# A change to a kernel

A Trainium2 kernel in raw Bass for eight cores. Each change is traced through the code before it is run; then its result is given, and at the end why.

## The inputs

From the reference program:

~~~python
D_MODEL = 1024
BATCH = 4
SEQ = 4096
DEPTH = 1
N_META = 16
CONV_WIDTH = D_MODEL
CONV_KERNEL = 31
POOL_WIDTH = D_MODEL
POOL_WINDOWS = (2, 4, 8, 16)
N_POOL_GROUPS = len(POOL_WINDOWS)
POOL_GROUP_DIM = POOL_WIDTH // N_POOL_GROUPS
N_BRANCHES = 2
D_FF = int(math.ceil(8 * D_MODEL / 3 / 256) * 256)
D_IN = 2 * CONV_WIDTH + POOL_WIDTH + N_BRANCHES * D_MODEL
RMS_EPS = 1e-6
LN_EPS = 1e-5
kernel_name = "hybrid_conv_pool_gated_encoder_block"
def setup_inputs(seed: int = 0) -> dict:
    key = jax.random.key(seed)
    ks = jax.random.split(key, 24)
    f32 = jnp.float32
    L, D = DEPTH, D_MODEL
    def nrm(k, shape, fan_in):
        return jax.random.normal(k, shape, f32) * (fan_in ** -0.5)
    def gain(k, shape):
        return 1.0 + 0.05 * jax.random.normal(k, shape, f32)
    return {
        "x": jax.random.normal(ks[0], (BATCH, SEQ, D), f32),
        "meta_tokens": jax.random.normal(ks[1], (N_META, D), f32),
        "g_mix": gain(ks[2], (L, D)),
        "w_in": nrm(ks[3], (L, D, D_IN), D),
        "b_gate": 0.02 * jax.random.normal(ks[4], (L, N_BRANCHES * D), f32),
        "w_dw": nrm(ks[5], (L, CONV_KERNEL, CONV_WIDTH), CONV_KERNEL),
        "b_dw": 0.02 * jax.random.normal(ks[6], (L, CONV_WIDTH), f32),
        "ln_g": gain(ks[7], (L, CONV_WIDTH)),
        "ln_b": 0.02 * jax.random.normal(ks[8], (L, CONV_WIDTH), f32),
        "w_conv_out": nrm(ks[9], (L, CONV_WIDTH, D), CONV_WIDTH),
        "w_pool": nrm(ks[10], (L, N_POOL_GROUPS, POOL_GROUP_DIM, POOL_GROUP_DIM), POOL_GROUP_DIM),
        "pool_scale": gain(ks[11], (L, POOL_WIDTH)),
        "w_pool_out": nrm(ks[12], (L, POOL_WIDTH, D), POOL_WIDTH),
        "w_o": nrm(ks[13], (L, D, D), D),
        "g_ffn": gain(ks[14], (L, D)),
        "w_ffn_gate": nrm(ks[15], (L, D, D_FF), D),
        "w_ffn_up": nrm(ks[16], (L, D, D_FF), D),
        "w_ffn_down": nrm(ks[17], (L, D_FF, D), D_FF),
        "g_final": gain(ks[18], (D,)),
    }
~~~

## The kernel

This version passes the check below. Parts that the changes do not touch are left out, as marked.

~~~python
import collections
import numpy as np
import concourse.bass as bass
import concourse.mybir as mybir
from concourse.bass_utils import run_bass_kernel_spmd
F32 = mybir.dt.float32
BF16 = mybir.dt.bfloat16
ALU = mybir.AluOpType
AF = mybir.ActivationFunctionType
D = 1024
KC = 8
SEQ = 4096
BATCH = 4
NMETA = 16
DFF = 2816
NFC = DFF // 128
NCORES = 8
TOK = 2048
TT = 512
NB = TOK // TT
HALO = 15
NPC = 5
PW = 416
EXT = NPC * PW
HE = EXT // 2
HP = PW // 2
NG = 16
KW = 31
WINS = (2, 4, 8, 16)
RMS_EPS = 1e-6
LN_EPS = 1e-5
NSLOT = 9
NZT = 21
PIECES = ((0, 256), (256, 256), (512, 256), (768, 416), (1184, 448), (1632, 448))
NX = len(PIECES)
RW = TOK // 2 + 12
RWP = 1040
HALVES = ((0, 1024), (1024, 1024))
S_W = 1040
FD_PARTS = ((0, 0, TT), (1, 0, TT), (2, 0, TT), (3, 0, 256), (3, 256, 256))
(PC_BGA, PC_BGB, PC_PSC, PC_GMIX, PC_GFFN, PC_GFIN) = range(0, 48, 8)
PC_BDW, PC_LNG, PC_LNB = 48, 64, 80
PC_COLS = 96
START = """q00 q01 q03 q02 a00 a01 a02 a03 S0 q11 n00 q10 n01 a10 q12 q13 a11 a12 t00 a13 t02 S1 t01 q23 n10 t03
# ... lines 45 to 48 left out
REACH = {0: (HALO // 2 - 1, PIECES[0][1]), NX - 1: (0, HALO + TOK + 7 - PIECES[-1][0])}
def window_steps(c):
    return max(1, WINS[c // 2].bit_length() - 1 + (WINS[c // 2] > 2))
def rix(g):
    return g % 2 + (4 if g // 2 == KC - 1 else 2 * (g // 2 % 2))
class Plan:
# ... lines 55 to 68 left out
    def put(self, *name):
        self.order.append(name)
    def pump(self, n):
        for _ in range(n):
            if self.bg:
                self.step(self.bg.popleft())
# ... lines 75 to 106 left out
    def load(self, n=1):
        for _ in range(n):
            if self.nld < len(self.weights):
                self.put("ld", self.nld)
                self.nld += 1
    def release(self, *names):
        for n in names:
            self.freed.append(n)
            self.load()
# ... lines 116 to 150 left out
    def windows_done(self, c):
        while ("w", c, 1, window_steps(c) - 1) in self.bg:
            self.step(self.bg.popleft())
    def vg(self, c):
        for p in range(NPC):
            self.put("vg", c, p)
            if p == 2:
                self.put("ao", c, 0)
            self.pump(1)
        self.put("ao", c, 1)
        self.release(f"gate{c}", f"val{c}")
    def conv(self, c):
        self.windows_done(c)
        for g in (2 * c, 2 * c + 1):
            for h in range(2):
                self.put("cv", g, h)
            self.put("acc", g)
            self.pump(1)
            if g + 4 < NG:
                self.put("cw", g + 4)
    def ztile(self, key):
        i, by = self.zfree.popleft()
        self.z[key] = i
        self.zfrom[key] = by
        return i
# ... lines 176 to 188 left out
        self.ztile("po3")
# ... lines 190 to 249 left out
    def gate(self, n, c, b):
        self.ztile((n, c, b))
        self.put(n, c, b)
    def pooled(self, c, b):
        while not self.zfree:
            self.pump(1)
        self.gate("B", c, b)
        self.put("P", c, b)
        self.pump(1)
    def merge(self, c, b):
        self.put("C", c, b)
        for n in "AB":
            self.zfree.append((self.z[n, c, b], ("C", c, b)))
    def fold(self, g):
        for ki in range(2):
            for h in range(2):
                self.put("fold", g, ki, h)
        if g == 1:
            self.zfree.append((self.z["po3"], ("fold", 1, 1, 1)))
            self.release("wpl1", "po2")
        else:
            self.release(f"wpl{g}", f"po{2 * g}", f"po{2 * g + 1}")
        self.pump(2)
    def stage_ffn(self):
# ... lines 274 to 301 left out
                self.put("wfd", j - 2)
        for b in range(3):
            self.put("h2", b)
        for n in range(len(FD_PARTS)):
            for c in range(KC):
                self.put("fd", n, c)
                if c == 1 and n > 0:
                    self.put("sp", n - 1)
                if c == (4 if n == 4 else 3) and n > 0:
                    self.put("on", n - 1)
                    if n == 1:
                        self.put("h2", 3)
        self.put("sp", 4)
        self.put("on", 4)
    def tiles_of(self, name):
        k = name[0]
        if k == "t":
            return [(name, [f"pool{name[2]}"])]
        if k == "vg":
            return [(("gt",) + name[1:], [f"gate{name[1]}"]), (("vl",) + name[1:], [f"val{name[1]}"])]
        if k in "AB":
            return [(name, [f"g{k}{name[1]}"])]
        if k == "C":
            return [(name, [f"co{name[1]}"])]
        if k == "fold":
            g = name[1]
            return [(name, [f"wpl{g}", f"po{2 * g}", f"po{2 * g + 1}"])]
        if k == "lnst":
            return [(("lm", name[1]), []), (("lq", name[1]), [])]
        if k == "wo":
            return [(name, [f"wo{name[2]}"])]
        if k == "gu":
            return [(("fg",) + name[1:], [f"fg{name[1]}"]), (("fu",) + name[1:], [f"fu{name[1]}"])]
        if k in ("S", "cv", "P", "rs", "fd", "sp"):
            return [(name, [])]
        return []
    def count(self):
        self.nth = {}
        kinds = collections.Counter()
        self.tile, self.bank, self.before, self.final = {}, {}, {}, {}
        had = {}
        ring = 0
        for name in self.order:
            kinds[name[0]] += 1
            self.nth[name] = kinds[name[0]]
            for key, weights in self.tiles_of(name):
                self.tile[key] = len(self.tile) + 1
                for w in weights:
                    self.final[w] = self.tile[key]
                if key[0] in ("S", "rs", "sp") or key in (("lm", 0), ("lq", 0)):
                    continue
                self.bank[key] = ring % 6
                self.before[key] = had.get(ring % 6)
                had[ring % 6] = key
                ring += 1
        self.slot, self.loads = {}, {}
        used = collections.Counter()
        where = list(range(NSLOT)) + [None] * len(self.weights)
        for n, w in enumerate(self.weights):
            s = n if n < NSLOT else self.slot[self.freed[n - NSLOT]]
            used[s] += 1
            self.slot[w] = s
            self.loads[w] = 16 * used[s]
class Queue:
    def __init__(self, engine):
        self.engine = engine
        self.passed = {}
    def wait_ge(self, sem, value):
        if value > self.passed.get(id(sem), 0):
            self.passed[id(sem)] = value
            self.engine.wait_ge(sem, value)
def build_nc():
    nc = bass.Bass("TRN2", target_bir_lowering=False)
    plan = Plan()
    nth, tile, z = plan.nth, plan.tile, plan.z
    def din(name, shape, dt=F32):
        return nc.dram_tensor(name, list(shape), dt, kind="ExternalInput")
# ... lines 379 to 389 left out
    ic_d = din("invc", [128, 32])
    cw_d = din("cw", [NG, 128, 512])
    pm_d = din("pmask", [128, 128])
    out_d = nc.dram_tensor("out", [NB, 128, KC * TT], F32, kind="ExternalOutput")
    r_d = nc.dram_tensor("rd", [2 * NB, TT], F32, kind="Internal")
    h1_d = nc.dram_tensor("h1d", [NB, 128, KC * TT], F32, kind="Internal")
    a_d = nc.dram_tensor("ad", [KC, 128, 2, HE], BF16, kind="Internal")
    top = nc.sbuf_top
    cur = [(nc.sbuf_base + 63) // 64 * 64]
    def at(name, shape, dt, off):
        t = nc.alloc_sbuf_tensor_at(name, list(shape), dt, offset=off)
        assert off + int(np.prod(shape[1:])) * mybir.dt.size(dt) <= top, (name, off, top)
        return t
    def reserve(nbytes):
        off = cur[0]
        cur[0] += (nbytes + 63) // 64 * 64
        assert cur[0] <= top, (cur[0], top)
        return off
    def alloc(name, shape, dt):
        return at(name, shape, dt, reserve(int(np.prod(shape[1:])) * mybir.dt.size(dt)))
    pc = alloc("pc_s", [128, PC_COLS], F32)
    ones = alloc("ones_s", [128, 128], F32)
    invc = alloc("invc_s", [128, 32], F32)
# ... lines 413 to 417 left out
    oB = reserve(KC * EXT * 4)
# ... lines 419 to 421 left out
    oZ = reserve(NZT * 2048)
# ... lines 423 to 435 left out
    pmask = at("pmask_s", [128, 128], F32, oW + 8192)
# ... lines 437 to 448 left out
    po3 = at("po3t", [128, 1024], BF16, oZ + z["po3"] * 2048)
    h1b = [at(f"h1b{i}", [128, KC, TT], F32, o) for i, o in enumerate((oM, oM + 16384, oZ + 16384, oW))]
    sq1 = [at(f"sq1_{i}", [128, TT], F32, oZ + i * 2048) for i in range(3)]
    ac1 = [at(f"ac1_{i}", [128, TT], F32, oZ + 6144 + i * 2048) for i in range(2)]
    sgf = [at(f"sgf{i}", [128, TT], F32, oZ + 10240 + i * 2048) for i in range(3)]
    vT = at("vT", [128, KC, TOK], BF16, oA)
    foff = [oM + i * 4096 for i in range(8)] + [oW + i * 4096 for i in range(4)] + \
           [oB + i * 4096 for i in range(10)]
    fT = [at(f"fT{j}", [128, TOK], BF16, foff[j]) for j in range(NFC)]
    FDB = NFC * 128 * 2
    fdoff = [oB + 40960 + i * FDB for i in range(4)] + [oZ + 16384 + i * FDB for i in range(4)]
    rq = [at(f"rq{i}", [128, 128], F32, oZ + 38912 + i * 512) for i in range(2)]
    rb = at("rb", [128, TT], F32, oZ + 38912 + 1024)
    wfd = [at(f"wfd{c}", [128, NFC, 128], BF16, fdoff[c]) for c in range(KC)]
    h2b = [at(f"h2b{i}", [128, KC, TT], F32, o) for i, o in enumerate((oA, oA + 16384, oS))]
    ps = [nc.alloc_psum_tensor(f"ps{i}", [128, 512], F32) for i in range(8)]
    sem = nc.alloc_semaphore
    d_x = [sem(f"d_x{i}") for i in range(NX)]
    d_pc, d_invc, d_pmask, d_po3, d_out = (sem(f"d_{n}") for n in ("pc", "invc", "pmask", "po3", "out"))
    d_slot = [sem(f"d_slot{i}") for i in range(NSLOT)]
    d_cw = [sem(f"d_cw{i}") for i in range(4)]
    d_ad = [sem(f"d_ad{i}") for i in range(4)]
# ... lines 471 to 473 left out
    d_h1 = [sem(f"d_h1{b}") for b in range(NB)]
    d_fd = [sem(f"d_fd{c}") for c in range(KC)]
    d_h2 = [sem(f"d_h2{i}") for i in range(3)]
    d_r = [sem("d_rstore"), sem("d_rload")]
    t_done = sem("t_done")
    a_sqx, a_rstd, a_psb, a_sg, a_conv, a_tanh, a_ln, a_silu, a_weff, a_sqh, a_rsh, a_gate, a_sqo, a_rso, a_take = (
        sem(f"a_{n}") for n in ("sqx", "rstd", "psb", "sg", "conv", "tanh", "ln", "silu", "weff", "sqh", "rsh", "gate",
                                "sqo", "rso", "take"))
    v_const, v_sqx, v_u, v_hb, v_win, v_a, v_acc, v_ln, v_weff, v_pool, v_merge, v_h1, v_v, v_f, v_h2, v_sumo, v_out = (
        sem(f"v_{n}") for n in ("const", "sqx", "u", "hb", "win", "a", "acc", "ln", "weff", "pool", "merge", "h1", "v",
                                "f", "h2", "sumo", "out"))
    g_sub, g_wps, g_sumh = (sem(f"g_{n}") for n in ("sub", "wps", "sumh"))
    e_rms, e_ln = eps[:, 0:1], eps[:, 1:2]
    def pcc(col, c):
        return pc[:, col + c:col + c + 1]
    def par(ap):
        return ap.rearrange("p (e x) -> p e x", e=2)
    def alt(ap):
        return ap.rearrange("p (x e) -> p e x", e=2)
    def w(name, k):
        return (po3 if name == "po3" else slot[plan.slot[name]])[:, k * 128:(k + 1) * 128]
    def wps(g, km):
        return slot[plan.slot[f"wpl{g}"]][:, km * 512:km * 512 + 256]
    def bank(key):
        if key in (("lm", 0), ("lq", 0)):
            return ps[6 if key[0] == "lm" else 7]
        return ps[plan.bank[key]]
    def normed(p, i):
        return 4 * nth["n", p, i // 4] - 3 + i % 4
    def full(p):
        return 4 * max(nth["n", p, 0], nth["n", p, 1])
    def adds_x(p, i):
        return nth["a", p, i] + sum(1 for q in (("q", 0, 2), ("q", 0, 3)) if plan.order.index(q) < plan.order.index(("a", p, i)))
    def squares_x(p, h):
        return nth["q", p, h] - sum(1 for q in (("q", 0, 2), ("q", 0, 3)) if plan.order.index(q) < plan.order.index(("q", p, h)))
    def reach(p):
        lo, hi = REACH.get(p, (0, PIECES[p][1]))
        return lo, hi, hi - lo
    W_AT = {}
# ... lines 513 to 516 left out
    def windows(c):
        return W_AT["w", c, 1, window_steps(c) - 1]
    def ln_at(h, g):
        n = 4
        for t in plan.order:
            if t[0] == "ln":
                n += (2 if t == ("ln", 1, 0) else 0) + (1 if t[2] in far(t[1]) else 2)
                if t == ("ln", h, g):
                    return n
    def far(h):
        return [g for g in range(NG) if (g % 3 if h else g % 2)]
    LN_ALL = max(ln_at(1, g) for g in range(NG))
    def sumh(b, c):
        return 7 * b + c
    def sumo(n, c):
        return 7 * n + c
    def acc_at(g, h, s):
        return 2 * g - 1 + s if g < NG - 2 else 2 * (NG - 3) + 4 * (g - NG + 2) + 2 * h + s + 1
    ACC_ALL = acc_at(NG - 1, 1, 1)
# ... lines 536 to 560 left out
            return v_f, nth[("gu",) + key[1:]]
        if k == "fd":
            return v_h2, nth[key]
    TANH = {}
    for t in plan.order:
        if t[0] in "AB":
            TANH[t] = len(TANH) + 1
    def z_free(key):
        by = plan.zfrom[key]
        if by is None:
            return v_acc, ACC_ALL
        if by[0] == "C":
            return v_merge, 2 * nth[by]
        if by[0] == "ln":
            return v_ln, ln_at(1, NG - 1) if by[1] else ln_at(0, NG - 1)
        if by[0] == "lncopy":
            return v_ln, ln_at(0, NG - 1) + 2
        return t_done, tile[by]
    def u_cols(b):
        x0 = (HALO + b % 2) // 2 + (b // 2) * TT
        return lambda k: uT[:, k, 1 - b % 2, x0:x0 + TT]
    def tensor(e):
        q = Queue(e)
        def empty(key):
            if plan.before[key] is not None:
                s, v = freed(plan.before[key])
                q.wait_ge(s, v)
        def loaded(name):
            if name == "po3":
                q.wait_ge(d_po3, 16)
            else:
                q.wait_ge(d_slot[plan.slot[name]], plan.loads[name])
        def chain(out, pairs):
            for i, (lhsT, rhs) in enumerate(pairs):
                m = e.matmul(out, lhsT=lhsT, rhs=rhs, start=i == 0, stop=i == len(pairs) - 1)
            m.then_inc(t_done, 1)
        def chain_of(out, pair):
            for i in range(KC):
                lhsT, rhs = pair(i)
                m = e.matmul(out, lhsT=lhsT, rhs=rhs, start=i == 0, stop=i == KC - 1)
            m.then_inc(t_done, 1)
        for t in plan.order:
# ... lines 603 to 616 left out
                def pair(i):
                    q.wait_ge(v_u, normed(p, i))
                    return w(f"pool{c}", i), uT[:, i, :, (o + lo) // 2:(o + hi) // 2]
# ... lines 620 to 649 left out
                def pair(i):
                    q.wait_ge(a_weff if c < 4 else v_weff, i + 1)
                    return weff[:, i, c * 128:(c + 1) * 128], mT[:, i, b % 2, (b // 2) * TT:(b // 2 + 1) * TT]
# ... lines 653 to 657 left out
                def pair(i):
                    q.wait_ge(d_rg[b // 2][i], 32)
                    return w(f"co{c}", i), actT[i][b]
# ... lines 661 to 683 left out
                def pair(i):
                    q.wait_ge(v_merge, 2 * nth["C", i, b])
                    return w(f"wo{c}", i), mrg[i][b]
# ... lines 687 to 693 left out
            elif k == "gu":
                _, j, b = t
                tok = slice(b * TT, (b + 1) * TT)
                for key, name in ((("fg", j, b), f"fg{j}"), (("fu", j, b), f"fu{j}")):
                    loaded(name)
                    empty(key)
                    def pair(i):
                        q.wait_ge(v_v, KC * b + i + 1)
                        return w(name, i), vT[:, i, tok]
                    chain_of(bank(key)[:], pair)
            elif k == "fd":
                _, n, c = t
                b, o, m = FD_PARTS[n]
                q.wait_ge(d_fd[c], 16)
                q.wait_ge(v_f, nth["gu", NFC - 1, b])
                empty(t)
                chain(bank(t)[:, 0:m], [(wfd[c][:, j, :], fT[j][:, b * TT + o:b * TT + o + m]) for j in range(NFC)])
            elif k == "sp":
                n = t[1]
                m = FD_PARTS[n][2]
                if n < 4:
                    q.wait_ge(v_sumo, sumo(n, 7))
                    q.wait_ge(a_rso, max(2 * n - 1, 0))
                    for j in range(4):
                        i = e.matmul(ps[6][32 * j:32 * j + 32, 0:m // 4], lhsT=ones[:, 0:32],
                                     rhs=ac1[n % 2][:, j * m // 4:(j + 1) * m // 4], start=True, stop=True,
                                     tile_position=(0, 32 * j))
                    i.then_inc(t_done, 1)
                else:
                    q.wait_ge(a_rso, 2 * n - 1)
                    q.wait_ge(v_sumo, sumo(n, 6))
                    e.matmul(ps[6][:, 0:m], lhsT=ones[:], rhs=ac1[n % 2][:, 0:m], start=True, stop=False)
                    q.wait_ge(a_sqo, KC * len(FD_PARTS))
                    e.matmul(ps[6][:, 0:m], lhsT=ones[:], rhs=sq1[(KC - 1) % 3][:, 0:m], start=False,
                             stop=True).then_inc(t_done, 1)
    def scalar(e):
        q = Queue(e)
        def act(out, in_, func, bias=None, scale=1.0):
            if bias is None:
                return e.activation(out=out, in_=in_, func=func, scale=scale)
            return e.activation(out=out, in_=in_, func=func, scale=scale, bias=bias)
        q.wait_ge(v_const, 3)
        act(warm[:], e_rms, AF.Ln, bias=e_rms)
        for t in plan.order:
            k = t[0]
            if k == "q":
                _, p, h = t
                if p > 0 or h < 2:
                    o, n = PIECES[p]
                    q.wait_ge(d_x[p], 16)
                    act(sqx[:, 2 * h:2 * h + 2, o:o + n], xb[p][:, 2 * h:2 * h + 2, :], AF.Square).then_inc(a_sqx, 1)
            elif k == "S":
                p = t[1]
# ... lines 747 to 813 left out
                        q.wait_ge(t_done, tile["rs", b - 2])
# ... lines 815 to 831 left out
            elif k == "gu":
# ... lines 833 to 835 left out
                if nth[t] > 3:
                    q.wait_ge(v_f, nth[t] - 3)
                act(sgf[(nth[t] - 1) % 3][:], bank(key)[:], AF.Silu).then_inc(a_gate, 1)
            elif k == "fd":
                _, n, c = t
                b, o, m = FD_PARTS[n]
                q.wait_ge(v_h2, nth[t])
                if c == 0:
                    if n > 1:
                        q.wait_ge(t_done, tile["sp", n - 2])
                    out = ac1[n % 2]
                else:
                    if c > 3:
                        q.wait_ge(v_sumo, sumo(n, c - 3))
                    elif n > 0:
                        q.wait_ge(v_sumo, sumo(n - 1, {1: 7, 2: 5, 3: 6}[c]))
                    out = sq1[c % 3]
                act(out[:, 0:m], h2b[b % 3][:, c, o:o + m], AF.Square).then_inc(a_sqo, 1)
            elif k == "sp":
                n = t[1]
                m = FD_PARTS[n][2]
                q.wait_ge(t_done, tile[t])
                if n < 4:
                    if n > 0:
                        q.wait_ge(d_r[0], 16 * n)
                    act(rq[0][:, 0:m // 4], ps[6][:, 0:m // 4], AF.Ln, bias=e_rms).then_inc(a_rso, 1)
                    q.wait_ge(a_rso, 2 * n + 1)
                    act(rq[1][:, 0:m // 4], rq[0][:, 0:m // 4], AF.Exp, scale=-0.5).then_inc(a_rso, 1)
                else:
                    q.wait_ge(v_sumo, sumo(n, 6))
                    act(sq1[0][:, 0:m], ps[6][:, 0:m], AF.Ln, bias=e_rms).then_inc(a_rso, 1)
                    q.wait_ge(a_rso, 2 * n + 1)
                    q.wait_ge(v_out, KC * n)
                    act(ps[7][:, 0:m], sq1[0][:, 0:m], AF.Exp, scale=-0.5).then_inc(a_take, 1)
            elif k == "on":
                n = t[1]
                if n < 4:
                    m = FD_PARTS[n][2]
                    q.wait_ge(d_r[1], 16 * (n + 1))
                    if n > 0:
                        q.wait_ge(v_out, KC * n)
                    act(ps[7][:, 0:m], rb[:, 0:m], AF.Copy).then_inc(a_take, 1)
    def vector(e):
        q = Queue(e)
        def tt(out, a, b, op):
            return e.tensor_tensor(out=out, in0=a, in1=b, op=op)
        def stt(out, a, s, b, op0, op1):
            return e.scalar_tensor_tensor(out=out, in0=a, scalar=s, in1=b, op0=op0, op1=op1)
        e.memset(ones[:], 1.0 / D).then_inc(v_const, 1)
        e.memset(eps[:, 0:1], RMS_EPS).then_inc(v_const, 1)
        e.memset(eps[:, 1:2], LN_EPS).then_inc(v_const, 1)
        done = collections.Counter()
        used = [0, 0]
        def window(c, half, s):
# ... lines 890 to 895 left out
            own = alt(psb[c][:, HALO + t0:HALO + t0 + n])
            q.wait_ge(a_psb, nth["t", NX - 1 if half else 3, c])
            if wd == 2:
                tt(m, alt(psb[c][:, lo:lo + n]), own, ALU.subtract).then_inc(v_win, 1)
                done["win"] += 1
                return
# ... lines 902 to 922 left out
        for t in plan.order:
# ... lines 924 to 1038 left out
            elif k == "vn":
                _, b, c = t
                q.wait_ge(a_rsh, 2 * (b + 1))
                q.wait_ge(v_h1, nth["wo", b, c])
                stt(vT[:, c, b * TT:(b + 1) * TT], h1b[b][:, c, :], pcc(PC_GFFN, c), ps[7][:], ALU.mult,
                    ALU.mult).then_inc(v_v, 1)
            elif k == "gu":
                _, j, b = t
                key = ("fu", j, b)
                q.wait_ge(t_done, tile[key])
                q.wait_ge(a_gate, nth[t])
                if j < 12:
                    q.wait_ge(d_h1[(0, 1, 3)[j // 4]], 16)
                tt(fT[j][:, b * TT:(b + 1) * TT], bank(key)[:], sgf[(nth[t] - 1) % 3][:], ALU.mult).then_inc(v_f, 1)
            elif k == "fd":
                _, n, c = t
                b, o, m = FD_PARTS[n]
                x = h2b[b % 3][:, c, o:o + m]
                q.wait_ge(t_done, tile[t])
                q.wait_ge(d_h2[b % 3], 16 * (b // 3 + 1))
                tt(x, bank(t)[:, 0:m], x, ALU.add).then_inc(v_h2, 1)
                if c > 0 and (n, c) != (4, KC - 1):
                    a = ac1[n % 2][:, 0:m]
                    q.wait_ge(a_sqo, nth[t])
                    q.wait_ge(v_sumo, sumo(n, c - 1))
                    tt(a, a, sq1[c % 3][:, 0:m], ALU.add).then_inc(v_sumo, 1)
            elif k == "on":
                n = t[1]
                b, o, m = FD_PARTS[n]
                q.wait_ge(a_take, n + 1)
                q.wait_ge(v_h2, KC * (n + 1))
                for c in range(KC):
                    x = h2b[b % 3][:, c, o:o + m]
                    stt(x, x, pcc(PC_GFIN, c), ps[7][:, 0:m], ALU.mult, ALU.mult).then_inc(v_out, 1)
    def gpsimd(e):
        q = Queue(e)
        source = {}
        for c in range(KC):
# ... lines 1077 to 1083 left out
        for t in plan.order:
            k = t[0]
            if k == "x":
                p = t[1]
                if p:
                    o, n = PIECES[p]
                    e.dma_start(out=xb[p][:].rearrange("p k t -> p (k t)"),
                                in_=xp_d.ap()[:, KC * o:KC * (o + n)]).then_inc(d_x[p], 16)
            elif k == "ld":
                name = plan.weights[t[1]]
# ... lines 1094 to 1110 left out
                    q.wait_ge(t_done, tile["cv", g - 4, 1])
# ... lines 1112 to 1124 left out
            elif k == "sub":
                _, h, g = t
                d = d_sb[g][:, h * TT:(h + 1) * TT]
                q.wait_ge(v_ln, 1 if h == 0 else 2)
                e.tensor_tensor(out=d, in0=d, in1=zt[z["mean", h]][:], op=ALU.subtract).then_inc(g_sub, 1)
            elif k == "xr":
                b = t[1]
                if b == 0:
                    q.wait_ge(t_done, tile["P", 7, 3])
                    e.dma_start(out=h1b[0][:].rearrange("p k t -> p (k t)"), in_=xr_d.ap()[0]).then_inc(d_xr[0], 16)
            elif k == "wo":
                _, b, c = t
                if c > 0:
                    a = ac1[b % 2][:]
                    q.wait_ge(a_sqh, nth[t])
                    q.wait_ge(g_sumh, sumh(b, c - 1))
                    e.tensor_tensor(out=a, in0=a, in1=sq1[c % 3][:], op=ALU.add).then_inc(g_sumh, 1)
            elif k == "wfd":
                c = t[1]
                q.wait_ge(t_done, tile["wo", NB - 1, KC - 1])
                if c > 3:
                    q.wait_ge(d_h1[2], 16)
                e.dma_start(out=wfd[c][:].rearrange("p j m -> p (j m)"), in_=w_fd.ap()[c]).then_inc(d_fd[c], 16)
    def sync(e):
        q = Queue(e)
        e.dma_start(out=xb[0][:].rearrange("p k t -> p (k t)"), in_=xp_d.ap()[:, 0:KC * PIECES[0][1]]).then_inc(d_x[0], 16)
        e.dma_start(out=pc[:], in_=pc_d.ap()).then_inc(d_pc, 16)
        e.dma_start(out=invc[:], in_=ic_d.ap()).then_inc(d_invc, 16)
        for t in plan.order:
            k = t[0]
            if k == "setup":
                q.wait_ge(v_u, KC * NX)
                e.dma_start(out=pmask[:], in_=pm_d.ap()).then_inc(d_pmask, 16)
            elif k == "im":
                c = t[1]
                for h in range(2):
                    q.wait_ge(d_ad[2 * (c % 2) + h], 16 * (c // 2 + 1))
                if c == 1:
                    q.wait_ge(v_win, max(windows(6), windows(7)))
                elif c == KC - 1:
                    q.wait_ge(v_win, max(W_AT.values()))
                    for h in range(2):
                        q.wait_ge(d_ad[h], 16 * 4)
                for g in (2 * c, 2 * c + 1):
                    if 1 < c < KC - 1:
                        q.wait_ge(t_done, tile["cv", g - 4, 1])
# ... lines 1171 to 1175 left out
            elif k == "si":
                _, h, c = t
                q.wait_ge(a_silu, 2 * nth[t])
                for g in (2 * c, 2 * c + 1):
                    r0 = 64 * (g % 2)
                    e.dma_start(out=cell[c][r0:r0 + 64, :, h, 1, :], in_=actX[g][h]).then_inc(d_rg[h][c], 16)
            elif k == "xr":
# ... lines 1183 to 1185 left out
                if b:
                    q.wait_ge(t_done, tile["P", 7, 3])
                    if b == 2:
                        q.wait_ge(v_merge, 2 * nth["C", 7, 3])
                    e.dma_start(out=h1b[b][:].rearrange("p k t -> p (k t)"), in_=xr_d.ap()[b]).then_inc(d_xr[b], 16)
            elif k == "vn":
                _, b, c = t
                if c == KC - 1:
                    q.wait_ge(v_v, KC * (b + 1))
                    e.dma_start(out=h1_d.ap()[b], in_=h1b[b][:].rearrange("p k t -> p (k t)")).then_inc(d_h1[b], 16)
            elif k == "h2":
                b = t[1]
                q.wait_ge(d_h1[b], 16)
                q.wait_ge(t_done, tile["fu", NFC - 1, 3])
                if b == 3:
                    q.wait_ge(d_out, 16)
                e.dma_start(out=h2b[b % 3][:].rearrange("p k t -> p (k t)"), in_=h1_d.ap()[b]).then_inc(d_h2[b % 3], 16)
            elif k == "sp":
                n = t[1]
                m = FD_PARTS[n][2]
                if n < 4:
                    q.wait_ge(a_rso, 2 * n + 2)
                    e.dma_start(out=r_d.ap()[n:n + 1, 0:m].rearrange("o (j m) -> (o j) m", j=4),
                                in_=rq[1][0::32, 0:m // 4]).then_inc(d_r[0], 16)
                    q.wait_ge(d_r[0], 16 * (n + 1))
                    if n > 0:
                        q.wait_ge(a_take, n)
                    e.dma_start(out=rb[:, 0:m], in_=bass.AP(r_d, n * TT, [[0, 128], [1, m]])).then_inc(d_r[1], 16)
            elif k == "on":
                n = t[1]
                b, o, m = FD_PARTS[n]
                if m == TT:
                    q.wait_ge(v_out, KC * (n + 1))
                    e.dma_start(out=out_d.ap()[b], in_=h2b[b % 3][:].rearrange("p k t -> p (k t)")).then_inc(d_out, 16)
                else:
                    for c in range(0, KC, 2):
                        q.wait_ge(v_out, KC * n + c + 2)
                        e.dma_start(out=out_d.ap()[b].rearrange("p (k t) -> p k t", k=KC)[:, c:c + 2, o:o + m],
                                    in_=h2b[b % 3][:, c:c + 2, o:o + m]).then_inc(d_out, 16)
        q.wait_ge(d_out, 16 * (3 + 2 * 4))
    with nc.Block() as block:
        block.tensor(tensor)
        block.scalar(scalar)
# ... lines 1229 to 1232 left out
def _cols(wm, n):
    k = wm.shape[0] // 128
    return np.ascontiguousarray(wm.reshape(k, 128, n, 128).transpose(2, 1, 0, 3)).reshape(n, 128, k * 128)
def _host_inputs(inputs):
# ... lines 1237 to 1239 left out
    def arr(name):
        return np.asarray(inputs[name], f32)[0]
    def fm(v):
        return np.asarray(v, f32).reshape(KC, 128).T
    pc = np.zeros((128, PC_COLS), f32)
# ... lines 1245 to 1257 left out
    pmask = np.zeros((128, 128), f32)
    pmask[0::2, 0::2] = 1.0 / D
    pmask[1::2, 1::2] = 1.0 / D
    T = SEQ + NMETA
    w_pool = arr("w_pool")
    shared = {
# ... lines 1264 to 1269 left out
        "w_ffn_gate": _cols(arr("w_ffn_gate"), NFC),
        "w_ffn_up": _cols(arr("w_ffn_up"), NFC),
        "w_ffn_down": _cols(arr("w_ffn_down"), 8),
        "pc": pc, "pmask": pmask, "cw": cw.reshape(NG, 128, 512),
    }
    maps = []
    for core in range(NCORES):
# ... lines 1277 to 1283 left out
        invc = np.zeros((128, 32), f32)
# ... lines 1285 to 1300 left out
        maps.append(m)
    return maps
def _gather(results, core):
    o = np.asarray(results[core]["out"]).reshape(2, 2, 128, KC, TT)
    return o.transpose(0, 4, 1, 3, 2).reshape(TOK, D)
_NC_CACHE = {}
def kernel(**inputs):
    maps = _host_inputs(inputs)
    if "nc" not in _NC_CACHE:
        _NC_CACHE["nc"] = build_nc()
    nc = _NC_CACHE["nc"]
    res = run_bass_kernel_spmd(nc, maps, core_ids=list(range(NCORES)))
    out = np.empty((BATCH, SEQ, D), np.float32)
    for core in range(NCORES):
        b, half = core // 2, core % 2
        out[b, half * TOK:(half + 1) * TOK] = _gather(res.results, core)
    return out
~~~

## The check

Each version is built for the chip and then run in the instruction-level simulator with its race detector on. The run must end, and the outputs must be finite and agree with the reference within bounds. A version can fail by a data race, a semaphore race, a deadlock, NaN or inf, wrong values, a read of memory that it has not written, or a refusal by the build. The simulator fills memory that was never written with NaN and refuses most reads of bytes that still belong to an earlier tile. The race detector takes semaphore waits and drains, with what follows from them, as order. Queue order serves between TensorE's matmuls and transposes, except in the row-tile case below; on another engine it does not order a compute instruction's write after an earlier compute instruction's read, whatever the distance. It also counts as data races, when nothing orders them, two engines on one PSUM bank and 32-partition quadrant, reads included; two matmuls from different row tiles of one tiling mode into one bank and quadrant; and two Pool instructions in which different Q7 cores both read or both write the same 16 partitions, the cores being counted from each operand's start partition. A wait on an engine's compute instruction covers its earlier compute instructions. Most reads of SBUF or PSUM bytes last written under another tensor's name are refused, padding included.

## Change 1, to the kernel above

~~~diff
--- before.py
+++ after.py
@@ -37,7 +37,12 @@
 RWP = 1040
 HALVES = ((0, 1024), (1024, 1024))
 S_W = 1040
-FD_PARTS = ((0, 0, TT), (1, 0, TT), (2, 0, TT), (3, 0, 256), (3, 256, 256))
+LT = 128
+LO = TT - LT
+FD_PARTS = ((0, 0, TT), (1, 0, TT), (2, 0, TT), (3, 0, LO))
+NP = len(FD_PARTS)
+TMW = 256
+NTM = D // TMW
 (PC_BGA, PC_BGB, PC_PSC, PC_GMIX, PC_GFFN, PC_GFIN) = range(0, 48, 8)
 PC_BDW, PC_LNG, PC_LNB = 48, 64, 80
 PC_COLS = 96
@@ -302,17 +307,24 @@
                 self.put("wfd", j - 2)
         for b in range(3):
             self.put("h2", b)
-        for n in range(len(FD_PARTS)):
+        self.put("lastw",)
+        for n in range(NP):
             for c in range(KC):
                 self.put("fd", n, c)
                 if c == 1 and n > 0:
                     self.put("sp", n - 1)
-                if c == (4 if n == 4 else 3) and n > 0:
+                if c == 3 and n > 0:
                     self.put("on", n - 1)
                     if n == 1:
                         self.put("h2", 3)
-        self.put("sp", 4)
-        self.put("on", 4)
+        for i in range(NTM):
+            self.put("tm", i)
+            if i == 0:
+                self.put("sp", NP - 1)
+            if i < NTM - 1:
+                self.put("pr", i)
+        self.put("pr", NTM - 1)
+        self.put("fin",)
     def tiles_of(self, name):
         k = name[0]
         if k == "t":
@@ -332,7 +344,7 @@
             return [(name, [f"wo{name[2]}"])]
         if k == "gu":
             return [(("fg",) + name[1:], [f"fg{name[1]}"]), (("fu",) + name[1:], [f"fu{name[1]}"])]
-        if k in ("S", "cv", "P", "rs", "fd", "sp"):
+        if k in ("S", "cv", "P", "rs", "fd", "sp", "tm"):
             return [(name, [])]
         return []
     def count(self):
@@ -390,7 +402,10 @@
     ic_d = din("invc", [128, 32])
     cw_d = din("cw", [NG, 128, 512])
     pm_d = din("pmask", [128, 128])
-    out_d = nc.dram_tensor("out", [NB, 128, KC * TT], F32, kind="ExternalOutput")
+    gf_d = din("gfin", [1, D])
+    out_d = nc.dram_tensor("out", [NB - 1, 128, KC * TT], F32, kind="ExternalOutput")
+    oute_d = nc.dram_tensor("out_e", [128, KC * LO], F32, kind="ExternalOutput")
+    outt_d = nc.dram_tensor("out_t", [LT, D], F32, kind="ExternalOutput")
     r_d = nc.dram_tensor("rd", [2 * NB, TT], F32, kind="Internal")
     h1_d = nc.dram_tensor("h1d", [NB, 128, KC * TT], F32, kind="Internal")
     a_d = nc.dram_tensor("ad", [KC, 128, 2, HE], BF16, kind="Internal")
@@ -460,11 +475,19 @@
     rq = [at(f"rq{i}", [128, 128], F32, oZ + 38912 + i * 512) for i in range(2)]
     rb = at("rb", [128, TT], F32, oZ + 38912 + 1024)
     wfd = [at(f"wfd{c}", [128, NFC, 128], BF16, fdoff[c]) for c in range(KC)]
+    wfd4 = [at(f"wfdq{i}", [128, 4, NFC, 128], BF16, fdoff[4 * i]) for i in range(2)]
+    xt = [at("xt0", [LT, 3 * TMW], F32, oB + 63488), at("xt1", [LT, TMW], F32, oZ + 41984)]
+    gt = at("gt", [LT, D], F32, oZ + 10240)
+    tst = at("tst", [LT, NTM, 6], F32, oZ + 14336)
+    tmv = at("tmv", [LT, 2], F32, oZ + 14464)
+    tb = at("tb", [LT, 1], F32, oZ + 14496)
+    tl = at("tl", [LT, 1], F32, oZ + 14528)
+    tr = at("tr", [LT, 1], F32, oZ + 14560)
     h2b = [at(f"h2b{i}", [128, KC, TT], F32, o) for i, o in enumerate((oA, oA + 16384, oS))]
     ps = [nc.alloc_psum_tensor(f"ps{i}", [128, 512], F32) for i in range(8)]
     sem = nc.alloc_semaphore
     d_x = [sem(f"d_x{i}") for i in range(NX)]
-    d_pc, d_invc, d_pmask, d_po3, d_out = (sem(f"d_{n}") for n in ("pc", "invc", "pmask", "po3", "out"))
+    d_pc, d_invc, d_pmask, d_po3, d_out, d_xt, d_gt = (sem(f"d_{n}") for n in ("pc", "invc", "pmask", "po3", "out", "xt", "gt"))
     d_slot = [sem(f"d_slot{i}") for i in range(NSLOT)]
     d_cw = [sem(f"d_cw{i}") for i in range(4)]
     d_ad = [sem(f"d_ad{i}") for i in range(4)]
@@ -476,13 +499,13 @@
     d_h2 = [sem(f"d_h2{i}") for i in range(3)]
     d_r = [sem("d_rstore"), sem("d_rload")]
     t_done = sem("t_done")
-    a_sqx, a_rstd, a_psb, a_sg, a_conv, a_tanh, a_ln, a_silu, a_weff, a_sqh, a_rsh, a_gate, a_sqo, a_rso, a_take = (
+    a_sqx, a_rstd, a_psb, a_sg, a_conv, a_tanh, a_ln, a_silu, a_weff, a_sqh, a_rsh, a_gate, a_sqo, a_rso, a_take, a_tr, a_tm = (
         sem(f"a_{n}") for n in ("sqx", "rstd", "psb", "sg", "conv", "tanh", "ln", "silu", "weff", "sqh", "rsh", "gate",
-                                "sqo", "rso", "take"))
-    v_const, v_sqx, v_u, v_hb, v_win, v_a, v_acc, v_ln, v_weff, v_pool, v_merge, v_h1, v_v, v_f, v_h2, v_sumo, v_out = (
+                                "sqo", "rso", "take", "tr", "tm"))
+    v_const, v_sqx, v_u, v_hb, v_win, v_a, v_acc, v_ln, v_weff, v_pool, v_merge, v_h1, v_v, v_f, v_h2, v_sumo, v_out, v_tm, v_tmo = (
         sem(f"v_{n}") for n in ("const", "sqx", "u", "hb", "win", "a", "acc", "ln", "weff", "pool", "merge", "h1", "v",
-                                "f", "h2", "sumo", "out"))
-    g_sub, g_wps, g_sumh = (sem(f"g_{n}") for n in ("sub", "wps", "sumh"))
+                                "f", "h2", "sumo", "out", "tm", "tmo"))
+    g_sub, g_wps, g_sumh, g_tm = (sem(f"g_{n}") for n in ("sub", "wps", "sumh", "tm"))
     e_rms, e_ln = eps[:, 0:1], eps[:, 1:2]
     def pcc(col, c):
         return pc[:, col + c:col + c + 1]
@@ -528,6 +551,8 @@
     LN_ALL = max(ln_at(1, g) for g in range(NG))
     def sumh(b, c):
         return 7 * b + c
+    def xt_at(i):
+        return xt[0][:, i * TMW:(i + 1) * TMW] if i < 3 else xt[1][:]
     def sumo(n, c):
         return 7 * n + c
     def acc_at(g, h, s):
@@ -561,6 +586,8 @@
             return v_f, nth[("gu",) + key[1:]]
         if k == "fd":
             return v_h2, nth[key]
+        if k == "tm":
+            return v_tm, 2 * key[1] + 1
     TANH = {}
     for t in plan.order:
         if t[0] in "AB":
@@ -711,21 +738,22 @@
             elif k == "sp":
                 n = t[1]
                 m = FD_PARTS[n][2]
-                if n < 4:
-                    q.wait_ge(v_sumo, sumo(n, 7))
-                    q.wait_ge(a_rso, max(2 * n - 1, 0))
+                q.wait_ge(v_sumo, sumo(n, 7))
+                q.wait_ge(a_rso, max(2 * n - 1, 0))
+                if n < NP - 1:
                     for j in range(4):
                         i = e.matmul(ps[6][32 * j:32 * j + 32, 0:m // 4], lhsT=ones[:, 0:32],
                                      rhs=ac1[n % 2][:, j * m // 4:(j + 1) * m // 4], start=True, stop=True,
                                      tile_position=(0, 32 * j))
                     i.then_inc(t_done, 1)
                 else:
-                    q.wait_ge(a_rso, 2 * n - 1)
-                    q.wait_ge(v_sumo, sumo(n, 6))
-                    e.matmul(ps[6][:, 0:m], lhsT=ones[:], rhs=ac1[n % 2][:, 0:m], start=True, stop=False)
-                    q.wait_ge(a_sqo, KC * len(FD_PARTS))
-                    e.matmul(ps[6][:, 0:m], lhsT=ones[:], rhs=sq1[(KC - 1) % 3][:, 0:m], start=False,
-                             stop=True).then_inc(t_done, 1)
+                    chain(ps[6][:, 0:m], [(ones[:], ac1[n % 2][:, 0:m])])
+            elif k == "tm":
+                i = t[1]
+                empty(t)
+                wide = wfd4[i // 2][:, 2 * (i % 2):2 * (i % 2) + 2]
+                chain(bank(t)[:, 0:TMW].rearrange("p (c m) -> p c m", c=2),
+                      [(fT[j][:, 3 * TT + LO:4 * TT], wide[:, :, j, :]) for j in range(NFC)])
     def scalar(e):
         q = Queue(e)
         def act(out, in_, func, bias=None, scale=1.0):
@@ -855,32 +883,45 @@
                 n = t[1]
                 m = FD_PARTS[n][2]
                 q.wait_ge(t_done, tile[t])
-                if n < 4:
+                if n < NP - 1:
                     if n > 0:
                         q.wait_ge(d_r[0], 16 * n)
                     act(rq[0][:, 0:m // 4], ps[6][:, 0:m // 4], AF.Ln, bias=e_rms).then_inc(a_rso, 1)
                     q.wait_ge(a_rso, 2 * n + 1)
                     act(rq[1][:, 0:m // 4], rq[0][:, 0:m // 4], AF.Exp, scale=-0.5).then_inc(a_rso, 1)
                 else:
-                    q.wait_ge(v_sumo, sumo(n, 6))
                     act(sq1[0][:, 0:m], ps[6][:, 0:m], AF.Ln, bias=e_rms).then_inc(a_rso, 1)
                     q.wait_ge(a_rso, 2 * n + 1)
                     q.wait_ge(v_out, KC * n)
                     act(ps[7][:, 0:m], sq1[0][:, 0:m], AF.Exp, scale=-0.5).then_inc(a_take, 1)
             elif k == "on":
                 n = t[1]
-                if n < 4:
-                    m = FD_PARTS[n][2]
-                    q.wait_ge(d_r[1], 16 * (n + 1))
-                    if n > 0:
-                        q.wait_ge(v_out, KC * n)
-                    act(ps[7][:, 0:m], rb[:, 0:m], AF.Copy).then_inc(a_take, 1)
+                m = FD_PARTS[n][2]
+                q.wait_ge(d_r[1], 16 * (n + 1))
+                if n > 0:
+                    q.wait_ge(v_out, KC * n)
+                act(ps[7][:, 0:m], rb[:, 0:m], AF.Copy).then_inc(a_take, 1)
+            elif k == "fin":
+                q.wait_ge(v_tm, 2 * NTM + 2)
+                act(tl[:], tmv[:, 1:2], AF.Ln, bias=tb[:]).then_inc(a_tr, 1)
+                q.wait_ge(a_tr, 1)
+                act(tr[:], tl[:], AF.Exp, scale=-0.5).then_inc(a_tr, 1)
+                q.wait_ge(a_tr, 2)
+                for i in range(2):
+                    q.wait_ge(g_tm, i + 1)
+                    act(xt_at(i), xt_at(i), AF.Copy, scale=tr[:]).then_inc(a_tm, 1)
     def vector(e):
         q = Queue(e)
         def tt(out, a, b, op):
             return e.tensor_tensor(out=out, in0=a, in1=b, op=op)
         def stt(out, a, s, b, op0, op1):
             return e.scalar_tensor_tensor(out=out, in0=a, scalar=s, in1=b, op0=op0, op1=op1)
+        def add_square(n, c):
+            m = FD_PARTS[n][2]
+            a = ac1[n % 2][:, 0:m]
+            q.wait_ge(a_sqo, nth["fd", n, c])
+            q.wait_ge(v_sumo, sumo(n, c - 1))
+            tt(a, a, sq1[c % 3][:, 0:m], ALU.add).then_inc(v_sumo, 1)
         e.memset(ones[:], 1.0 / D).then_inc(v_const, 1)
         e.memset(eps[:, 0:1], RMS_EPS).then_inc(v_const, 1)
         e.memset(eps[:, 1:2], LN_EPS).then_inc(v_const, 1)
@@ -1057,11 +1098,10 @@
                 q.wait_ge(t_done, tile[t])
                 q.wait_ge(d_h2[b % 3], 16 * (b // 3 + 1))
                 tt(x, bank(t)[:, 0:m], x, ALU.add).then_inc(v_h2, 1)
-                if c > 0 and (n, c) != (4, KC - 1):
-                    a = ac1[n % 2][:, 0:m]
-                    q.wait_ge(a_sqo, nth[t])
-                    q.wait_ge(v_sumo, sumo(n, c - 1))
-                    tt(a, a, sq1[c % 3][:, 0:m], ALU.add).then_inc(v_sumo, 1)
+                if c == 0 and n > 0:
+                    add_square(n - 1, KC - 1)
+                elif c > 1:
+                    add_square(n, c - 1)
             elif k == "on":
                 n = t[1]
                 b, o, m = FD_PARTS[n]
@@ -1070,6 +1110,33 @@
                 for c in range(KC):
                     x = h2b[b % 3][:, c, o:o + m]
                     stt(x, x, pcc(PC_GFIN, c), ps[7][:, 0:m], ALU.mult, ALU.mult).then_inc(v_out, 1)
+            elif k == "tm":
+                i = t[1]
+                if i == 0:
+                    add_square(NP - 1, KC - 1)
+                    q.wait_ge(d_xt, 128)
+                q.wait_ge(t_done, tile[t])
+                tt(xt_at(i), bank(t)[:, 0:TMW], xt_at(i), ALU.add).then_inc(v_tm, 1)
+                q.wait_ge(v_tm, 2 * i + 1)
+                e.bn_stats(out=tst[:, i, :], in_=xt_at(i)).then_inc(v_tm, 1)
+                if i == NTM - 1:
+                    q.wait_ge(v_tm, 2 * NTM)
+                    e.bn_aggr(out=tmv[:], in_=tst[:].rearrange("p a b -> p (a b)")).then_inc(v_tm, 1)
+                    q.wait_ge(v_tm, 2 * NTM + 1)
+                    stt(tb[:], tmv[:, 0:1], tmv[:, 0:1], e_rms, ALU.mult, ALU.add).then_inc(v_tm, 1)
+            elif k == "pr":
+                i = t[1]
+                b, o, m = FD_PARTS[NP - 1]
+                q.wait_ge(a_take, NP)
+                q.wait_ge(v_h2, KC * NP)
+                for c in (2 * i, 2 * i + 1):
+                    x = h2b[b % 3][:, c, o:o + m]
+                    stt(x, x, pcc(PC_GFIN, c), ps[7][:, 0:m], ALU.mult, ALU.mult).then_inc(v_out, 1)
+            elif k == "fin":
+                q.wait_ge(d_gt, 16)
+                q.wait_ge(a_tr, 2)
+                for i in range(2, NTM):
+                    stt(xt_at(i), xt_at(i), tr[:], gt[:, i * TMW:(i + 1) * TMW], ALU.mult, ALU.mult).then_inc(v_tmo, 1)
     def gpsimd(e):
         q = Queue(e)
         source = {}
@@ -1145,6 +1212,13 @@
                 if c > 3:
                     q.wait_ge(d_h1[2], 16)
                 e.dma_start(out=wfd[c][:].rearrange("p j m -> p (j m)"), in_=w_fd.ap()[c]).then_inc(d_fd[c], 16)
+            elif k == "tm":
+                i = t[1]
+                if i < 2:
+                    q.wait_ge(d_gt, 16)
+                    q.wait_ge(v_tm, 2 * i + 2)
+                    e.tensor_tensor(out=xt_at(i), in0=xt_at(i), in1=gt[:, i * TMW:(i + 1) * TMW],
+                                    op=ALU.mult).then_inc(g_tm, 1)
     def sync(e):
         q = Queue(e)
         e.dma_start(out=xb[0][:].rearrange("p k t -> p (k t)"), in_=xp_d.ap()[:, 0:KC * PIECES[0][1]]).then_inc(d_x[0], 16)
@@ -1193,6 +1267,16 @@
                 if c == KC - 1:
                     q.wait_ge(v_v, KC * (b + 1))
                     e.dma_start(out=h1_d.ap()[b], in_=h1b[b][:].rearrange("p k t -> p (k t)")).then_inc(d_h1[b], 16)
+                if b == NB - 1:
+                    q.wait_ge(d_h1[b], 16)
+                    q.wait_ge(t_done, tile["wo", b, c])
+                    for k8 in range(KC):
+                        x = xt_at(k8 // 2)[:, k8 % 2 * 128:k8 % 2 * 128 + 128]
+                        src = bass.AP(h1_d, (b * 128 * KC + k8) * TT + LO, [[1, LT], [KC * TT, 128]])
+                        e.dma_start(out=x, in_=src).then_inc(d_xt, 16)
+            elif k == "lastw":
+                q.wait_ge(v_f, NFC * NB)
+                e.dma_start(out=gt[:], in_=bass.AP(gf_d, 0, [[0, LT], [1, D]])).then_inc(d_gt, 16)
             elif k == "h2":
                 b = t[1]
                 q.wait_ge(d_h1[b], 16)
@@ -1203,7 +1287,7 @@
             elif k == "sp":
                 n = t[1]
                 m = FD_PARTS[n][2]
-                if n < 4:
+                if n < NP - 1:
                     q.wait_ge(a_rso, 2 * n + 2)
                     e.dma_start(out=r_d.ap()[n:n + 1, 0:m].rearrange("o (j m) -> (o j) m", j=4),
                                 in_=rq[1][0::32, 0:m // 4]).then_inc(d_r[0], 16)
@@ -1214,15 +1298,21 @@
             elif k == "on":
                 n = t[1]
                 b, o, m = FD_PARTS[n]
-                if m == TT:
-                    q.wait_ge(v_out, KC * (n + 1))
-                    e.dma_start(out=out_d.ap()[b], in_=h2b[b % 3][:].rearrange("p k t -> p (k t)")).then_inc(d_out, 16)
-                else:
-                    for c in range(0, KC, 2):
-                        q.wait_ge(v_out, KC * n + c + 2)
-                        e.dma_start(out=out_d.ap()[b].rearrange("p (k t) -> p k t", k=KC)[:, c:c + 2, o:o + m],
-                                    in_=h2b[b % 3][:, c:c + 2, o:o + m]).then_inc(d_out, 16)
-        q.wait_ge(d_out, 16 * (3 + 2 * 4))
+                q.wait_ge(v_out, KC * (n + 1))
+                e.dma_start(out=out_d.ap()[b], in_=h2b[b % 3][:].rearrange("p k t -> p (k t)")).then_inc(d_out, 16)
+            elif k == "pr":
+                c = 2 * t[1]
+                b, o, m = FD_PARTS[NP - 1]
+                q.wait_ge(v_out, KC * (NP - 1) + c + 2)
+                e.dma_start(out=oute_d.ap().rearrange("p (k t) -> p k t", k=KC)[:, c:c + 2, :],
+                            in_=h2b[b % 3][:, c:c + 2, o:o + m]).then_inc(d_out, 16)
+            elif k == "fin":
+                q.wait_ge(a_tm, 2)
+                e.dma_start(out=outt_d.ap()[:, 0:2 * TMW], in_=xt[0][:, 0:2 * TMW]).then_inc(d_out, 16)
+                for i in range(2, NTM):
+                    q.wait_ge(v_tmo, i - 1)
+                    e.dma_start(out=outt_d.ap()[:, i * TMW:(i + 1) * TMW], in_=xt_at(i)).then_inc(d_out, 16)
+        q.wait_ge(d_out, 16 * (NP - 1 + KC // 2 + 1 + NTM - 2))
     with nc.Block() as block:
         block.tensor(tensor)
         block.scalar(scalar)
@@ -1270,6 +1360,7 @@
         "w_ffn_gate": _cols(arr("w_ffn_gate"), NFC),
         "w_ffn_up": _cols(arr("w_ffn_up"), NFC),
         "w_ffn_down": _cols(arr("w_ffn_down"), 8),
+        "gfin": np.asarray(inputs["g_final"], f32).reshape(1, D),
         "pc": pc, "pmask": pmask, "cw": cw.reshape(NG, 128, 512),
     }
     maps = []
@@ -1301,7 +1392,11 @@
         maps.append(m)
     return maps
 def _gather(results, core):
-    o = np.asarray(results[core]["out"]).reshape(2, 2, 128, KC, TT)
+    o = np.empty((NB, 128, KC, TT), np.float32)
+    o[:NB - 1] = np.asarray(results[core]["out"]).reshape(NB - 1, 128, KC, TT)
+    o[NB - 1, :, :, :LO] = np.asarray(results[core]["out_e"]).reshape(128, KC, LO)
+    o[NB - 1, :, :, LO:] = np.asarray(results[core]["out_t"]).reshape(LT, KC, 128).transpose(2, 1, 0)
+    o = o.reshape(2, 2, 128, KC, TT)
     return o.transpose(0, 4, 1, 3, 2).reshape(TOK, D)
 _NC_CACHE = {}
 def kernel(**inputs):
~~~

### Trace

1. Hunks in order.
- Constants: `LT`=128, `LO`=384, `FD_PARTS` has four parts, the last `(3, 0, 384)`; `NP`=4, `TMW`=256, `NTM`=4.
- Plan: adds "lastw", "tm", "pr" and "fin"; "on" is planned only for n=0..2; "tm" becomes a tile that takes ring banks.
- DRAM: `gfin`, `out` with 3 blocks, `out_e`, `out_t`.
- SBUF: `wfd4`, `xt`, `gt`, `tst`, `tmv`, `tb`, `tl`, `tr`.
- Semaphores: `d_xt`, `d_gt`, `a_tr`, `a_tm`, `v_tm`, `v_tmo`, `g_tm`. Helpers `xt_at` and a `freed` case for "tm".
- Tensor: "sp" reworked, "tm" matmuls added.
- Scalar: "sp" and "on" thresholds, "fin".
- Vector: `add_square` delayed by one trip; "tm", "pr", "fin".
- Pool: "tm" multiply for i<2.
- Sync: "vn" gains the `xt` load, "lastw" loads `gt`, then the "on", "pr" and "fin" stores.
- Host: `gfin` and `_gather`.

2. Space. `oB` is KC*EXT*4 = 8*2080*4 = 66560 bytes. The last `wfd` slot there ends at 40960+4*5632 = 63488, and `xt0` takes 3*256*4 = 3072, ending at 66560 exactly. `oZ` is 21*2048 = 43008. `rb` ends at 38912+1024+2048 = 41984, and `xt1` ends at 43008. `gt` covers 10240..14336 (sgf0 and sgf1), and the small tiles lie inside sgf2 (14336..16384). All fit.

3. Does `gt` overwrite a live `sgf`? "lastw" does `q.wait_ge(v_f, NFC * NB)` = 88, which is the last "gu" multiply, the last reader of `sgf`. That line closes it. The small tiles are written by Vector, and `tl` and `tr` by Scalar behind `v_tm`, after v_f's final value has been passed through t_done of "fd", whose tensor side waits `v_f`, so they also come later.

4. Delayed squares. For n=0 the adds run at c=2..7 for squares 1..6, and square 7 is added at fd(1,0). `sumo(n,c)`=7n+c gives 7 after that add. Scalar's square for (n,3) with n>0 waits `sumo(n-1, 6)`, and (1,1) waits 7 of the previous part, which Vector produces in fd(1,0). fd(1,0) itself needs t_done, the loads and, through `a_sqo`, Scalar's square of (0,7), which Scalar issues before (1,1), so no cycle comes from it. Does `sp(0)`, planned at c==1 of n=1, find its 7 sums? The fd(1,0) add precedes it. This closes. The last part's seventh square is added at tm 0, and sp(3) follows in the plan after tm 0; its wait is 28 and the value is 28.

5. "pr" waits `a_take` at NP=4. "on" 0..2 give three increments and sp(3) gives the fourth. sp(3) waits `v_out` 24 = 3*8, already produced by "on" 0..2. The output total is 3 "on", 4 "pr", 1+2 "fin" = 10, and the final wait is NP-1+4+1+2 = 10 times 16. It agrees.

6. Now the `xt` load in the "vn" branch of sync. The code there is `if c == KC - 1:` with the store `...then_inc(d_h1[b], 16)`, and then `if b == NB - 1:` with `q.wait_ge(d_h1[b], 16)`. The second `if` stands at the branch's own level, four columns inside `elif`, beside the first `if` rather than within it. It is therefore taken for every c of b=3.

7. Trip by hand. At vn(2,7) only the store runs. At vn(3,0), c=0, so the store is skipped; b==3, and sync waits `d_h1[3]` >= 16. What raises `d_h1[3]`? The printed increment is the store at c==7 of b=3, issued by this same sync queue. Is vn(3,7) planned after vn(3,0)? The planning lines are left out, but tensor's "gu" waits `v_v` at KC*b+i+1 before reading `vT[:, i, tok]`, and Vector raises `v_v` once per "vn"; those thresholds fit only c counted 0..7 within b. So the store stands seven "vn" entries behind the wait.

8. Could the wrapper skip the wait? `Queue.wait_ge` drops a value already passed; for `d_h1[3]` nothing on sync has been passed before, so 16 > 0 and the wait is emitted. Could another queue raise `d_h1[3]`? Its other printed uses are waits: Vector's "gu" with `d_h1[(0, 1, 3)[j // 4]]`, Pool's "wfd" on `d_h1[2]`, and sync's "h2". The left-out sync lines fall in the "im"-to-"xr" region, not in "vn". Sync therefore stalls on itself, and Vector's "gu" for j=8 then stalls on `d_h1[3]` too.

9. A count points the same way: tm 0 waits `d_xt` 128 = 8 DMAs of 16, one round, whereas the branch as written would issue eight rounds, 1024, with later rounds rewriting `xt`. It would matter only if the stall in step 7 did not come first.

10. Remaining places. `wfd4` reads bytes that the DMAs wrote under `wfd[c]`: offsets `fdoff[4*i]` with consecutive 5632-byte slots. The check refuses most reads of bytes last written under another tensor's name, so the "tm" matmuls look like a second fault. Also, "tm" prints no `d_fd` wait, but fd(3,7) has passed every `d_fd` on that engine. `stt` on `tmv` and `tb` is [128,1] in SBUF, with Vector waits on `v_tm` 9 before it and Scalar waiting 2*4+2 = 10. These counts agree.

11. Pool's multiply for i<2 waits `v_tm` 2i+2, after bn_stats has read the slice. Scalar's scaling waits `g_tm` i+1. Both are ordered, and Pool touches no PSUM, which the Trainium skill's PSUM page forbids it.

12. Weighing: sync's wait at vn(3,0) on its own later store is met on every schedule, before the feed-forward can finish and well before "tm" reads `wfd4`. The other name's read would be second. The forecast is a deadlock.

Verdict before the run: it deadlocks (chance of passing: 4 in 100).

### Result

The version was refused by the build.

~~~text
ValueError: Your last dimension for h1d ap.ap=[[1, 128], [4096, 128]] isn't contiguous! This results in O(n) DMAs for 1 element each. Fix or silence with `dma_start(..., allow_slow_non_contiguous=True)` or `with nc.allow_non_contiguous_dma(reason=...)`, which add [1, 1] padding
  line 1405, in kernel: _NC_CACHE["nc"] = build_nc()
  line 1321, in build_nc: block.sync(sync)
  line 1276, in sync: e.dma_start(out=x, in_=src).then_inc(d_xt, 16)
~~~

## Trying a fix

The build refuses the source of the new `xt` load: `[[1, 128], [4096, 128]]` walks `h1d` with tokens outside and features inside, so its last dimension steps KC*TT = 4096 elements and every descriptor carries one element. The `src = bass.AP(h1_d, ...)` line sets it off. A DMA that turns feature-major `h1` token-major is non-contiguous on one side, so the turn belongs on TensorE. Columns LO..TT of `h2b[0]` hold exactly this residual once block 3 is loaded; an fp32 identity matmul can add it in the "tm" group. Dropping the load also removes the self-wait of step 7, which this message hid. Step 10's other slip is mended too: `wfd` becomes views of `wfd4`, so writes and reads share one name.

~~~diff
--- before.py
+++ after.py
@@ -404,4 +404,5 @@
     pm_d = din("pmask", [128, 128])
     gf_d = din("gfin", [1, D])
+    eye_d = din("eye", [128, 128])
     out_d = nc.dram_tensor("out", [NB - 1, 128, KC * TT], F32, kind="ExternalOutput")
     oute_d = nc.dram_tensor("out_e", [128, KC * LO], F32, kind="ExternalOutput")
@@ -475,6 +476,6 @@
     rq = [at(f"rq{i}", [128, 128], F32, oZ + 38912 + i * 512) for i in range(2)]
     rb = at("rb", [128, TT], F32, oZ + 38912 + 1024)
-    wfd = [at(f"wfd{c}", [128, NFC, 128], BF16, fdoff[c]) for c in range(KC)]
     wfd4 = [at(f"wfdq{i}", [128, 4, NFC, 128], BF16, fdoff[4 * i]) for i in range(2)]
+    wfd = [wfd4[c // 4][:, c % 4] for c in range(KC)]
     xt = [at("xt0", [LT, 3 * TMW], F32, oB + 63488), at("xt1", [LT, TMW], F32, oZ + 41984)]
     gt = at("gt", [LT, D], F32, oZ + 10240)
@@ -484,9 +485,10 @@
     tl = at("tl", [LT, 1], F32, oZ + 14528)
     tr = at("tr", [LT, 1], F32, oZ + 14560)
+    eye = at("eye_s", [128, 128], F32, oZ + 14592)
     h2b = [at(f"h2b{i}", [128, KC, TT], F32, o) for i, o in enumerate((oA, oA + 16384, oS))]
     ps = [nc.alloc_psum_tensor(f"ps{i}", [128, 512], F32) for i in range(8)]
     sem = nc.alloc_semaphore
     d_x = [sem(f"d_x{i}") for i in range(NX)]
-    d_pc, d_invc, d_pmask, d_po3, d_out, d_xt, d_gt = (sem(f"d_{n}") for n in ("pc", "invc", "pmask", "po3", "out", "xt", "gt"))
+    d_pc, d_invc, d_pmask, d_po3, d_out, d_eye, d_gt = (sem(f"d_{n}") for n in ("pc", "invc", "pmask", "po3", "out", "eye", "gt"))
     d_slot = [sem(f"d_slot{i}") for i in range(NSLOT)]
     d_cw = [sem(f"d_cw{i}") for i in range(4)]
@@ -753,6 +755,16 @@
                 empty(t)
                 wide = wfd4[i // 2][:, 2 * (i % 2):2 * (i % 2) + 2]
-                chain(bank(t)[:, 0:TMW].rearrange("p (c m) -> p c m", c=2),
-                      [(fT[j][:, 3 * TT + LO:4 * TT], wide[:, :, j, :]) for j in range(NFC)])
+                b = NB - 1
+                q.wait_ge(d_eye, 16)
+                q.wait_ge(d_h2[b % 3], 16 * (b // 3 + 1))
+                out = bank(t)[:, 0:TMW].rearrange("p (c m) -> p c m", c=2)
+                for j in range(NFC):
+                    m = e.matmul(out, lhsT=fT[j][:, b * TT + LO:(b + 1) * TT], rhs=wide[:, :, j, :],
+                                 start=j == 0, stop=j == NFC - 1)
+                    if j == 0:
+                        for s in range(2):
+                            e.matmul(bank(t)[:, s * 128:(s + 1) * 128], lhsT=h2b[b % 3][:, 2 * i + s, LO:TT],
+                                     rhs=eye[:], start=False, stop=False)
+                m.then_inc(t_done, 1)
     def scalar(e):
         q = Queue(e)
@@ -1115,7 +1127,6 @@
                 if i == 0:
                     add_square(NP - 1, KC - 1)
-                    q.wait_ge(d_xt, 128)
                 q.wait_ge(t_done, tile[t])
-                tt(xt_at(i), bank(t)[:, 0:TMW], xt_at(i), ALU.add).then_inc(v_tm, 1)
+                e.tensor_copy(xt_at(i), bank(t)[:, 0:TMW]).then_inc(v_tm, 1)
                 q.wait_ge(v_tm, 2 * i + 1)
                 e.bn_stats(out=tst[:, i, :], in_=xt_at(i)).then_inc(v_tm, 1)
@@ -1212,5 +1223,5 @@
                 if c > 3:
                     q.wait_ge(d_h1[2], 16)
-                e.dma_start(out=wfd[c][:].rearrange("p j m -> p (j m)"), in_=w_fd.ap()[c]).then_inc(d_fd[c], 16)
+                e.dma_start(out=wfd[c].rearrange("p j m -> p (j m)"), in_=w_fd.ap()[c]).then_inc(d_fd[c], 16)
             elif k == "tm":
                 i = t[1]
@@ -1268,14 +1279,8 @@
                     q.wait_ge(v_v, KC * (b + 1))
                     e.dma_start(out=h1_d.ap()[b], in_=h1b[b][:].rearrange("p k t -> p (k t)")).then_inc(d_h1[b], 16)
-                if b == NB - 1:
-                    q.wait_ge(d_h1[b], 16)
-                    q.wait_ge(t_done, tile["wo", b, c])
-                    for k8 in range(KC):
-                        x = xt_at(k8 // 2)[:, k8 % 2 * 128:k8 % 2 * 128 + 128]
-                        src = bass.AP(h1_d, (b * 128 * KC + k8) * TT + LO, [[1, LT], [KC * TT, 128]])
-                        e.dma_start(out=x, in_=src).then_inc(d_xt, 16)
             elif k == "lastw":
                 q.wait_ge(v_f, NFC * NB)
                 e.dma_start(out=gt[:], in_=bass.AP(gf_d, 0, [[0, LT], [1, D]])).then_inc(d_gt, 16)
+                e.dma_start(out=eye[:], in_=eye_d.ap()).then_inc(d_eye, 16)
             elif k == "h2":
                 b = t[1]
@@ -1362,4 +1367,5 @@
         "w_ffn_down": _cols(arr("w_ffn_down"), 8),
         "gfin": np.asarray(inputs["g_final"], f32).reshape(1, D),
+        "eye": np.eye(128, dtype=np.float32),
         "pc": pc, "pmask": pmask, "cw": cw.reshape(NG, 128, 512),
     }
~~~

The strided `xt` load is gone, and sync no longer waits for its own later store. The identity takes bytes 14592..15104 of `oZ`, inside dead `sgf2`, after `v_f` 88. Block 3's part writes only columns 0..383 of `h2b[0]`, so 384..511 still hold `h1` when "tm" reads them behind `d_h2[0]` at 32. The first full-width matmul sets the written bits, so the fp32 ones accumulate. Risks: mixed fp32 and bf16 in one group, slicing the `wfd` views, and a fault in left-out lines. Chance of passing: 73 in 100.

The patched version passed the check.

The run confirms that the patched version builds and passes in the simulator; it was not run on a chip. The patch cures the refusal for the check: the strided load is gone, and TensorE now makes the transpose inside the "tm" group. It gives up the early load of `xt`, and needs `eye` and eight fp32 matmuls. No run tested alone the removed self-wait or the `wfd` views.

## Why change 1 failed

The rule comes from the build's own message: in a raw Bass kernel such as this one, a DMA whose last dimension is not contiguous is refused unless the call or its context allows it, and `e.dma_start(out=x, in_=src)` carries no allowance. The DMA page of the Trainium skill advises a contiguous last dimension and gives the cost, one descriptor per element; here that is 128*128 = 16384 elements per call. Before the change the printed lines read the block back only in the "h2" load, whose source `h1_d.ap()[b]` keeps its stored order and runs contiguously.

On a chip. The build refuses this version, so no program exists and nothing reaches a chip.

The trace in hindsight. No step examined the source pattern of the `xt` load; step 2 placed only its destination. Steps 6 to 9 studied its guard, waits and count, and step 9 counted "8 DMAs of 16" without reading the pattern, though its last step, `KC * TT`, was printed. It was assumed that the DMA would build, so step 12's forecast of a deadlock as the outcome was wrong: the version was never run. The DMA page's row on a non-contiguous last dimension gives reason to look; the refusal itself is stated only by the message.

The self-wait of steps 6 to 8 follows from the printed lines, with the order of the "vn" entries inferred from the printed thresholds, but it is a run-time stall and the refusal precedes it. No run showed it; the patched version drops the branch and so lacks it.

Step 10's `wfd`/`wfdq` name fault is likely real under the check's rule, though no run showed it. In the patched version the DMAs write and the matmuls read under the name of `wfd4`.

Step 4's wait of 28 for sp(3) is right: 7*3+7 = 28.

To carry over. When a change to a raw Bass kernel adds a DMA, above all one with a hand-built `bass.AP`, read the step of the last dimension on each side first: if it is greater than 1 over more than one element and neither the call nor its context carries a non-contiguous allowance, expect the build to refuse it, as here, before any ordering fault can show.
